# A change to a kernel

A Trainium2 kernel in raw Bass. Each change is traced through the code before it is run; then its result is given, and at the end why.

## The inputs

From the reference program:

~~~python
D_MODEL = 1024
BATCH = 1
SEQ = 256
DEPTH = 2
CHUNK = 64
N_MIXERS = 3
ALPHA = (2.0 * DEPTH) ** 0.25
BETA = (8.0 * DEPTH) ** -0.25
LN_EPS = 1e-5
RMS_EPS = 1e-6
SC_WIDTH = 3
MLA_HEADS = 8
QK_NOPE = 128
QK_ROPE = 64
V_HEAD = 128
Q_LORA = 3 * D_MODEL // 8
KV_LORA = D_MODEL // 4
ROPE_THETA = 10000.0
Q_BLOCK = 128
CONF_WIDTH = 31
D_FF = 4 * D_MODEL
N_A = len(range(0, DEPTH, N_MIXERS))
N_B = len(range(1, DEPTH, N_MIXERS))
N_C = len(range(2, DEPTH, N_MIXERS))
DEPTH_2 = 1
LEFT_CHUNKS = 8
BAND = LEFT_CHUNKS + 1
EPS = 1e-5
D_FF_2 = 2816
SSD_HEADS = 16
SSD_HEAD_DIM = 64
SSD_INNER = SSD_HEADS * SSD_HEAD_DIM
SSD_GROUPS = 2
SSD_STATE = 128
CONV_WIDTH = 4
CONV_DIM = SSD_INNER + 2 * SSD_GROUPS * SSD_STATE
ATT_HEADS = 8
ATT_HEAD_DIM = 64
ATT_INNER = ATT_HEADS * ATT_HEAD_DIM
MAX_REL = 256
MIX_WIDTH = SSD_INNER + ATT_INNER
PROJ_DIM = SSD_INNER + CONV_DIM + SSD_HEADS + 3 * ATT_INNER
_drawn_inputs = setup_inputs
def setup_inputs(seed=0):
    out = dict(first_inputs(seed))
    for name, value in second_inputs(seed + 1).items():
        if name != "x":
            out[name + "_2"] = value
    return out
def setup_inputs(seed=0):
    import zlib
    import numpy as np
    out = dict(_drawn_inputs(seed))
    spreads = {}
    factors = {'mla_g_q': 8.0,
     'mla_g_kv': 8.0,
     'ffn1_norm_2': 5.394,
     'mix_norm_2': 2.936,
     'conv_b_2': 15.315,
     'ssd_norm_2': 27.529,
     'rel_bias_2': 26.563,
     'ffn2_norm_2': 23.028,
     'final_norm_2': 22.773,
     'd_skip_2': 46.108}
    for name, (base, spread) in spreads.items():
        noise = np.random.default_rng([zlib.crc32(name.encode()), seed]).standard_normal(out[name].shape)
        drawn = base * np.exp(spread * noise) if base else spread * noise
        out[name] = __import__('jax').numpy.asarray(drawn.astype(out[name].dtype))
    for name, factor in factors.items():
        out[name] = (out[name] * factor).astype(out[name].dtype)
    return out
~~~

## The kernel

This version passes the check below. Parts that the changes do not touch are left out, as marked.

~~~python
from contextlib import ExitStack
import numpy as np
import concourse.bass as bass
from concourse import mybir
F32 = mybir.dt.float32
F32R = mybir.dt.float32r
BF16 = mybir.dt.bfloat16
ACT = mybir.ActivationFunctionType
ALU = mybir.AluOpType
AX_X = mybir.AxisListType.X
P = 128
TOKENS = 256
TILES = TOKENS // P
D = 1024
KD = D // P
HALF = 512
# ... lines 17 to 29 left out
NOPE, ROPE, Q_LORA, KV_LORA = 128, 64, 384, 256
KQ, KKV = Q_LORA // P, KV_LORA // P
QK_SCALE = float(NOPE + ROPE) ** -0.5
# ... lines 33 to 39 left out
Z0, XBC0, DT0 = 0, SSD_INNER, SSD_INNER + XBC
Q0 = DT0 + SSD_HEADS
K0, V0 = Q0 + ATT_INNER, Q0 + 2 * ATT_INNER
MASKED = -1.0e30
HIDDEN = 1.0e30
SC_TAPS, XBC_TAPS = 3, 4
# ... lines 46 to 53 stand in the diff
    c[:, C_ID:C_ID + P] = np.eye(P)
# ... lines 55 to 67 stand in the diff
    SG_CHUNKS = D_FF_2 // CHUNK_F
    SC_CHUNKS = D // CHUNK_F
    N_SC = 4 * SC_CHUNKS
    N_FF = 2 * FF_CHUNKS
    N_MLA = 4 + 4 + 2 + 4
    N_SG = 3 * SG_CHUNKS
# ... lines 74 to 78 left out
    S_MLA = S_FF[0] + N_FF
# ... lines 80 to 86 left out
    DQ, KV, UQ, UK, UV, WO = S_MLA, S_MLA + 2, S_MLA + 4, S_MLA + 8, S_MLA + 9, S_MLA + 10
    UQ_COLS = 2 * (NOPE + ROPE)
    KV_COLS = KV_LORA + 2 * ROPE
# ... lines 90 to 93 left out
    for m in range(UQ, UQ + 4):
        width[m], loads[m] = KQ * UQ_COLS, 4
# ... lines 96 to 104 left out
    with ExitStack() as ctx:
# ... lines 106 to 116 left out
        hh = sb("hh", [P, 2 * CT, TOKENS], F32R)
        hl = sb("hl", [P, 2 * CT, TOKENS], F32R)
# ... lines 119 to 121 left out
        tmp_d = sb("tmp_d", [P, HALF])
# ... lines 123 to 125 left out
        cst = sb("cst", [P, C_ALL])
        rows = sb("rows", [ROWS, P])
# ... lines 128 to 134 left out
        rstd = sb("rstd", [P, 4])
        sumsq = sb("sumsq", [P, 4])
        half_neg = sb("half_neg", [P, 1])
        mean_sq = sb("mean_sq", [P, TILES, 2])
        rms_part = sb("rms_part", [P, 3])
        rms_dev = sb("rms_dev", [P, TILES])
        arena = sb("arena", [P, 10368])
        acc = ctx.enter_context(nc.psum_tensor("acc", [P, 4, HALF], F32))
        up_banks = ctx.enter_context(nc.psum_tensor("up", [P, 4, HALF], F32))
        up = [up_banks[:, i, :] for i in range(4)]
# ... lines 145 to 151 stand in the diff
        def take(n, *dims):
            a = arena[:, at[0]:at[0] + n]
            at[0] += n
            if len(dims) == 2:
                a = a.rearrange("p (a b) -> p a b", a=dims[0])
            return a
        q_nope = take(HEADS * TOKENS, HEADS, TOKENS)
        k_nope = take(HEADS * TOKENS, HEADS, TOKENS)
# ... lines 160 to 165 stand in the diff
        v_a = normed
        b_sum = (arena[:, 0:HALF], arena[:, HALF:2 * HALF])
        h_sum = arena[:, 2 * HALF:3 * HALF]
        latent_q = normed[:, 0, 0:2 * Q_LORA].rearrange("p (t n) -> p t n", t=TILES)
        latent_kv = normed[:, 1, 0:2 * KV_LORA].rearrange("p (t n) -> p t n", t=TILES)
        at[0] = 0
        bc_t = take(4 * TOKENS, 4, TOKENS)
        xs_t = take(8 * TOKENS, 8, TOKENS)
        hankel = xs_t
        q_b = take(4 * TOKENS, 4, TOKENS)
        k_b = take(4 * TOKENS, 4, TOKENS)
        v_b = take(TILES * HALF, TILES, HALF)
        xdt = take(TILES * D, TILES, D)
        xdt_end = take(D)
        cb_diag = take(4 * P, 4, P)
        cb_off = take(2 * P, 2, P)
        k_pads = (k_b, gain[:, :].rearrange("p (a b) -> p a b", a=4))
        prob_b = arena[:, 0:2 * 384].rearrange("p (a b) -> p a b", a=2)
        dt_work = take(10 * 32, 10, 32)
        a_row = take(SSD_HEADS)
        dtb_row = take(SSD_HEADS)
        dskip_row = take(SSD_HEADS)
# ... lines 188 to 200 left out
        hi_done, lo_done, slab_used = sem("hi_done"), sem("lo_done"), sem("slab_used")
        act_step, dve_step, pool_step = sem("act_step"), sem("dve_step"), sem("pool_step")
        cols_turned, pool_ready, rms_taken = sem("cols_turned"), sem("pool_ready"), sem("rms_taken")
        class Sems:
            def __init__(self, part, names):
                self.s = {n: sem(f"{part}_{n}") for n in names.split()}
            def __getitem__(self, n):
                return self.s[n]
        NORMS = 8
        norm = [Sems(f"norm{b}", "rows rstd tok" + " stat" * (b <= 4) + " resid squares" * (b >= 4)) if b else None for b in range(NORMS)]
        turned, operand_high, operand_low, acc_part, seeded = (
            sem("turned"), sem("operand_high"), sem("operand_low"), sem("acc_part"), sem("seeded"))
        fresh = Sems("fresh", "sum act hidden turned hi")
# ... lines 214 to 220 stand in the diff
                        "y_sum z_gate y_gated sumsq rstd y_n y_ps_t y_hi y_lo gate")
        def up_view(w):
            return w.rearrange("(k p) n -> p k n", p=P)
        def up_chunks(w):
            return w.rearrange("(k p) (c f) -> p k c f", p=P, f=CHUNK_F)
# ... lines 226 to 246 left out
        latent_parts = ((hh, hl), (hh, hl), (xh, xl))
        def rope_queries(h):
            return hh[:, h // 2, h % 2 * P:(h % 2 + 1) * P]
        rope_high = ((slice(0, ROPE), 0), (slice(ROPE, P), 1))
        late_queries = slice(P, TOKENS)
        rope_keys, rope_key_rest = hl[:, 0, :], (hl[:, 1, :], hl[:, 2, :])
# ... lines 253 to 260 left out
        def _(sp):
            def load(m, dst, src):
                sp.dma_start(dst, src).then_inc(landed[m % RING], 16)
# ... lines 264 to 266 left out
            sp.dma_start(cst[:, 0:C_TRI], consts[:, 0:C_TRI]).then_inc(ident_landed, 16)
# ... lines 268 to 401 left out
        def _(pool):
            steps = [0]
            def then(ins):
                steps[0] += 1
                ins.then_inc(pool_step, 1)
                pool.wait_ge(pool_step, steps[0])
            nc.gpsimd.memset(zeros[:, :], 0.0).then_inc(pool_ready, 1)
            then(nc.gpsimd.memset(mask_row[:, :], 0.0))
            nc.gpsimd.memset(mask_row[0:1, 0:ATTN_CHUNK], HIDDEN).then_inc(pool_ready, 1)
            nc.gpsimd.memset(mask_ones[:, :, :], 1.0).then_inc(pool_ready, 1)
            then(nc.gpsimd.memset(half_neg[:, :], -0.5))
            pool.wait_ge(pool_ready, 3)
            then(nc.gpsimd.memset(k_rot[ROPE:P, 0, :], 0.0))
            then(nc.gpsimd.memset(k_rot[0:ROPE, 1, :], 0.0))
            pool.sem_inc(pool_ready, 1)
            pool.wait_ge(landed[0], 16)
            pool.dma_start(cst[:, C_TRI:], consts[:, C_TRI:]).then_inc(const_landed, 16)
            pool.dma_start(rows[ROW_SC:ROW_XBC, :], t["sc_conv_w"][0].rearrange("k (f p) -> (k f) p", p=P))\
                .then_inc(const_landed, 16)
            pool.dma_start(rows[ROW_XBC:ROW_XBC_B, :], t["conv_w_2"][0].rearrange("k (f p) -> (k f) p", p=P))\
                .then_inc(const_landed, 16)
            pool.dma_start(rows[ROW_XBC_B:ROWS, :], t["conv_b_2"][0].rearrange("(f p) -> f p", p=P))\
                .then_inc(const_landed, 16)
            def norm_rows(b, *pairs):
                for dst, v, n in pairs:
                    pool.dma_start(dst, spread(v, n)).then_inc(norm[b]["rows"], 16)
            def root(dst, src, eps):
                n = dst.shape[-1]
                then(nc.gpsimd.tensor_scalar(dst, src, eps, None, ALU.add))
                return nc.gpsimd.tensor_tensor(dst, dst, half_neg[:, :].to_broadcast([P, n]), ALU.pow)
            def layer_norm_root(b, tiles=range(TILES)):
                for tile in tiles:
                    pool.wait_ge(norm[b]["stat"], tile + 1)
                    root(rstd[:, tile:tile + 1], mean_var[:, tile, 1:2], LN_EPS).then_inc(norm[b]["rstd"], 1)
# ... lines 436 to 440 left out
            layer_norm_root(2)
            pool.dma_start(g_q, spread(t["mla_g_q"][0], Q_LORA)).then_inc(mla["rows"], 16)
            pool.dma_start(g_kv, spread(t["mla_g_kv"][0], KV_LORA)).then_inc(mla["rows"], 16)
            pool.wait_ge(norm[2]["tok"], 2 * TILES)
            norm_rows(3, (gain[:, :], t["ln_mix_g"][1], D), (bias[:, :], t["ln_mix_b"][1], D))
# ... lines 446 to 451 stand in the diff
                      (gain2[:, :], t["ffn1_norm_2"][0], D))
            def rms_root(b, eps=RMS_EPS, tiles=range(TILES)):
                for tile in tiles:
                    r = rstd[:, 2 + tile:3 + tile]
                    pool.wait_ge(norm[b]["squares"], 2 * tile + 1)
                    then(nc.gpsimd.tensor_scalar(r, mean_sq[:, tile, 0:1], eps, None, ALU.add))
                    pool.wait_ge(norm[b]["squares"], 2 * tile + 2)
                    then(nc.gpsimd.tensor_tensor(r, r, mean_sq[:, tile, 1:2], ALU.add))
                    nc.gpsimd.tensor_tensor(r, r, half_neg[:, :], ALU.pow).then_inc(norm[b]["rstd"], 1)
# ... lines 461 to 463 left out
            pool.dma_start(gain2[:, :], spread(t["ssd_norm_2"][0], D)).then_inc(hy["rows"], 16)
            rms_root(5, 4.0 * RMS_EPS)
            pool.dma_start(a_row, spread(t["a_log_2"][0], SSD_HEADS)).then_inc(hy["rows"], 16)
            pool.dma_start(dtb_row, spread(t["dt_bias_2"][0], SSD_HEADS)).then_inc(hy["rows"], 16)
            pool.dma_start(dskip_row, spread(t["d_skip_2"][0], SSD_HEADS)).then_inc(hy["rows"], 16)
            pool.wait_ge(norm[5]["tok"], 2 * TILES)
            then(nc.gpsimd.memset(k_pads[0][ATT_HD:P, :, :], 0.0))
            nc.gpsimd.memset(k_pads[1][0:ATT_HD, :, :], 0.0).then_inc(pool_ready, 1)
            pool.wait_ge(hy["rows"], 64)
            pool.wait_ge(hy["cum_rows"], 1)
            pool.dma_start(cum_kept, rows[0:TILES * SSD_HEADS, :]).then_inc(hy["cum_kept"], 16)
            for g in range(4):
# ... lines 476 to 478 left out
                nc.gpsimd.tensor_tensor(y, y, per_head(dskip_row[:, 8 * h:8 * h + 8]), ALU.mult).then_inc(hy["y_skip"], 1)
# ... lines 480 to 495 left out
            for tile in range(TILES):
                pool.wait_ge(hy["sumsq"], tile + 1)
                root(rstd[:, tile:tile + 1], sumsq[:, 2 + tile:3 + tile], RMS_EPS).then_inc(hy["rstd"], 1)
# ... lines 499 to 502 left out
        def _(act):
            steps = [0]
            def then(ins):
                steps[0] += 1
                ins.then_inc(act_step, 1)
                act.wait_ge(act_step, steps[0])
            def copy(dst, src, **kw):
                return nc.scalar.activation(dst, src, ACT.Copy, **kw)
# ... lines 511 to 521 left out
            def operand_hi(b, tiles=range(TILES)):
                for tile in tiles:
                    for h in range(2):
                        g = 2 * tile + h
                        act.wait_ge(turned, 4 * b + g + 1)
# ... lines 527 to 535 left out
            def acc_squares(b, last, parts):
                for n in parts:
# ... lines 538 to 576 left out
            for c in range(SC_CHUNKS):
# ... lines 578 to 611 left out
                copy(hh[:, CT * (c % 2):CT * (c % 2) + CT, :],
                     tmp_d[:, :].rearrange("p (f n) -> p f n", f=CT)).then_inc(sc["y_hi"], 1)
# ... lines 614 to 621 left out
            def first_chunks(n, s, k, func, src_ready, factor):
# ... lines 623 to 633 left out
                for tile in range(TILES):
                    act.wait_ge(fresh["turned"], TILES * n + tile + 1)
# ... lines 636 to 640 left out
            def mlp_part(i, b):
# ... lines 642 to 668 left out
                hidden_hi(hh[:, 0:CT, :])
# ... lines 670 to 675 left out
            def glu_part(i, b):
# ... lines 677 to 681 left out
                def hidden_hi(dst):
                    copy(dst, pair(tmp_d[:, :])).then_inc(q["hidden_hi"], 1)
                def end_hidden_hi():
                    copy(end_hi, tmp_d[:, :].rearrange("p (k n) -> p k n", k=2 * CT)).then_inc(q["hidden_hi"], 1)
# ... lines 686 to 691 left out
                def chunk(off, c, j, rounded):
# ... lines 693 to 698 left out
                    hidden_hi(hh[:, CT * par:CT * par + CT, :])
# ... lines 700 to 719 left out
                hidden_hi(hh[:, CT:2 * CT, :])
# ... lines 721 to 739 left out
            def latent_hi(g, k, n):
                act.wait_ge(mla["turned"], g + 1)
                copy(latent_parts[g][0][:, k:k + n, :],
                     latent_bank[g][:, 0:n * TOKENS].rearrange("p (k n) -> p k n", k=n)).then_inc(mla["t_hi"], 1)
            act.wait_ge(slab_used, DQ + 2)
            for tile in range(TILES):
                nc.scalar.activation((tmp_a, tmp_b)[tile][:, 0:Q_LORA],
                                     acc[:, 2 * tile, 0:Q_LORA], ACT.Square, scale=float(Q_LORA) ** -0.5,
                                     accum_out=sumsq[:, tile:tile + 1]).then_inc(mla["sumsq"], 1)
            round_slab(DQ + RING)
            round_slab(DQ + 1 + RING)
            for tile in range(TILES):
# ... lines 752 to 758 stand in the diff
            act.wait_ge(slab_used, KV + 2)
            copy(pe_raw[:, 0, :], up[3][:, 0:TOKENS]).then_inc(mla["pe"], 1)
            round_slab(KV + RING)
# ... lines 762 to 771 stand in the diff
                    round_slab(UQ + j + RING)
            round_slab(UQ + 2 + RING)
            for j in range(4):
# ... lines 775 to 781 stand in the diff
                    .then_inc(mla["k_out"], 1)
            def attention(i, scale, maxima, prob, s_tile, t_bank, o_hi, o_tiles):
                q = att[i]
                def exps(h):
                    act.wait_ge(q["negmax"], maxima * (h + 1))
                    if h >= 2:
                        act.wait_ge(q["turned"], h - 1)
# ... lines 789 to 795 left out
                def turned_out(g):
                    act.wait_ge(q["turned"], g + 1)
# ... lines 798 to 800 left out
                def output(g):
                    act.wait_ge(q["o_ps"], g + 1)
                    dst, src = o_tiles(g)
                    copy(o_hi(dst), src).then_inc(q["o_hi"], 1)
                return exps, turned_out, output
            def rope_parts_hi():
                for half, i in rope_high:
                    copy(hh[half, :, i * P:(i + 1) * P], q_rot[half, :, late_queries]).then_inc(mla["t_hi"], 1)
                for half, i in rope_high:
                    copy(rope_keys[half], k_rot[half, i, :]).then_inc(mla["t_hi"], 1)
                for half, i in rope_high:
                    copy(rope_key_rest[1 - i][half], k_rot[half, 1 - i, :]).then_inc(mla["t_hi"], 1)
            exps_a, turned_a, output_a = attention(0, -1.0, 2, prob_a, lambda h: up[h % 2], up[2],
                                                   lambda d: xh[d[0], d[1], :], mla_out)
            for h in range(HEADS + 3):
# ... lines 816 to 823 left out
                if h == 1:
                    act.wait_ge(slab_used, UV + 1)
                    copy(v_a[:, 0, :].rearrange("p (h n) -> p h n", h=2), acc[:, 0:2, :]).then_inc(mla["values"], 1)
                if 2 <= h <= 5:
                    act.wait_ge(mla["values"], TILES)
# ... lines 829 to 870 left out
            act.wait_ge(hy["rows"], 64)
# ... lines 872 to 893 left out
            def keys_queries(j):
                act.wait_ge(slab_used, HQK + j + 1)
                part = slice(CT * (j % 2), CT * (j % 2) + CT)
                src = up[2 + j % 2][:, :].rearrange("p (f n) -> p f n", f=CT)
                if j < 2:
                    copy(q_b[:, part, :], src, scale=float(ATT_HD) ** -0.5).then_inc(hy["qk_out"], 1)
                else:
                    copy(k_pads[0][half_rows(0), part, :], src[half_rows(0)])
                    copy(k_pads[1][half_rows(1), part, :], src[half_rows(1)]).then_inc(hy["qk_out"], 1)
# ... lines 903 to 953 left out
            for tile in range(TILES):
                act.wait_ge(hy["y_gated"], 1 + tile)
                nc.scalar.activation(z_gate[tile][:, :], y_tok[:, tile, :], ACT.Square, scale=float(D) ** -0.5,
                                     accum_out=sumsq[:, 2 + tile:3 + tile]).then_inc(hy["sumsq"], 1)
# ... lines 958 to 979 left out
            act.wait_ge(norm[7]["rstd"], 2)
            copy(x_tok[:, 1, 0:HALF], x_tok[:, 1, 0:HALF], scale=rstd[:, 3:4]).then_inc(norm[7]["resid"], 1)
        @block.vector
        def _(dve):
            steps = [0]
            vec = nc.vector
            def then(ins):
                steps[0] += 1
                ins.then_inc(dve_step, 1)
                dve.wait_ge(dve_step, steps[0])
# ... lines 990 to 1021 left out
            def layer_norm(b, last, rows_landed, ready, behind_first=None, before_sum=None, behind_sum=None, roots=(1, 2)):
                for tile in range(TILES):
# ... lines 1024 to 1034 left out
                    dve.wait_ge(norm[b]["rows"], rows_landed)
# ... lines 1036 to 1040 left out
                    dve.wait_ge(norm[b]["rstd"], roots[tile])
                    for c in HALVES:
                        vec.scalar_tensor_tensor(x[:, c], x[:, c], rstd[:, tile:tile + 1], bias[:, c],
                                                 ALU.mult, ALU.add).then_inc(norm[b][ready], 1)
# ... lines 1045 to 1053 left out
            def rms_root(b, tile):
                dve.wait_ge(rms_taken, (TILES if b == 7 else 0) + tile + 1)
                vec.reciprocal(rstd[:, 2 + tile:3 + tile], rms_dev[:, tile:tile + 1]).then_inc(norm[b]["rstd"], 1)
            def rms_norm(b, row, roots, rows_landed, tiles=range(TILES), of_acc=False):
                for tile in tiles:
                    dve.wait_ge(norm[b]["rstd"], roots[tile])
                    dve.wait_ge(norm[b]["rows"], rows_landed)
                    if b == 5:
                        dve.wait_ge(norm[b]["resid"], 2 * tile + 2)
                    for h, c in enumerate(HALVES):
                        src = acc[:, 2 * tile + h, :] if of_acc else x_tok[:, tile, c]
                        vec.scalar_tensor_tensor(normed[:, tile, c], src, rstd[:, 2 + tile:3 + tile],
                                                 row[:, c], ALU.mult, ALU.mult).then_inc(norm[b]["tok"], 1)
# ... lines 1067 to 1078 left out
            for c in range(SC_CHUNKS):
# ... lines 1080 to 1085 left out
                if c:
                    part_sum(c, 2, h_sum)
                    dve.wait_ge(sc["summed"], 3 * c)
                    vec.tensor_tensor(tmp_b[:, :], h_sum, tmp_a[:, :], ALU.mult).then_inc(sc["ch_made"], 1)
                else:
                    dve.wait_ge(slab_used, m + 3)
                    dve.wait_ge(sc["copied"], 3)
                    vec.tensor_tensor(tmp_b[:, :], up[2][:, :], tmp_a[:, :], ALU.mult).then_inc(sc["ch_made"], 1)
# ... lines 1094 to 1102 left out
                vec.tensor_tensor(tmp_d[:, :], b_sum[c % 2], tmp_c[:, :], ALU.mult).then_inc(sc["y_made"], 1)
# ... lines 1104 to 1106 left out
                rest(hl[:, CT * (c % 2):CT * (c % 2) + CT, :], tmp_d[:, :].rearrange("p (f n) -> p f n", f=CT),
                     hh[:, CT * (c % 2):CT * (c % 2) + CT, :]).then_inc(sc["chunk"], 1)
# ... lines 1109 to 1123 left out
            def first_chunks(n, s, k, both, ready):
                split_slab(s + 2)
                for tile in range(TILES):
# ... lines 1127 to 1129 left out
                    vec.tensor_tensor((tmp_c, tmp_d)[tile][:, 0:k * P], a, b, ALU.mult).then_inc(fresh["hidden"], 1)
                    split_slab(s + 3 + tile)
                for tile in range(TILES):
                    dve.wait_ge(fresh["hi"], TILES * n + tile + 1)
                    rest(hl[:, 0:k, tile * P:(tile + 1) * P], up[2 + tile][:, 0:k * P].rearrange("p (f n) -> p f n", f=k),
                         hh[:, 0:k, tile * P:(tile + 1) * P]).then_inc(ready, 1)
                split_slab(s + 5)
            def mlp_part(i):
                s, q, before = S_FF[i], mlp, i * (FF_CHUNKS - 2)
                def squared(c, par):
# ... lines 1140 to 1142 left out
                    vec.scalar_tensor_tensor(tmp_c[:, :], tmp_b[:, :], 0.0, tmp_b[:, :], ALU.max, ALU.mult)\
# ... lines 1144 to 1168 left out
            def glu_part(i):
# ... lines 1170 to 1173 left out
                def gated(c):
                    dve.wait_ge(q["gate"], c)
                    dve.wait_ge(q["summed"], 2 * c)
                    vec.tensor_tensor(tmp_d[:, :], tmp_b[:, :], tmp_c[:, :], ALU.mult).then_inc(q["hidden"], 1)
# ... lines 1178 to 1180 left out
                def chunk(c, j, split):
# ... lines 1182 to 1187 left out
                    hidden_lo(par, tmp_d).then_inc(q["chunk"], 1)
# ... lines 1189 to 1205 left out
                end_rest(tmp_d).then_inc(q["chunk"], 1)
# ... lines 1207 to 1214 left out
            split_slab(S_MLA + 3)
            dve.wait_ge(mla["rows"], 32)
            dve.wait_ge(mla["rstd"], 1)
            for tile in range(TILES):
                vec.scalar_tensor_tensor(latent_q[:, tile, :], acc[:, 2 * tile, 0:Q_LORA], rstd[:, tile:tile + 1], g_q,
                                         ALU.mult, ALU.mult).then_inc(mla["latent"], 1)
# ... lines 1221 to 1231 stand in the diff
                high, low = latent_parts[g]
                dve.wait_ge(mla["t_hi"], g + 1)
                rest(low[:, k:k + n, :], latent_bank[g][:, 0:n * TOKENS].rearrange("p (k n) -> p k n", k=n),
                     high[:, k:k + n, :]).then_inc(mla["t_lo"], 1)
            latent_rest(0, 0, 2)
            latent_rest(1, 2, 1)
            for tile in range(TILES):
                dve.wait_ge(mla["rstd"], 2 + tile)
                vec.scalar_tensor_tensor(latent_kv[:, tile, :], acc[:, 2 * tile + 1, 0:KV_LORA],
                                         rstd[:, 2 + tile:3 + tile], g_kv, ALU.mult, ALU.mult)\
                    .then_inc(mla["latent"], 1)
            split_slab(KV + RING)
            split_slab(KV + 1 + RING)
            latent_rest(2, KQ, 2)
            rotate(0, [(k_rot[c, i, :], c) for i, c in enumerate((slice(0, ROPE), slice(ROPE, P)))])
            for j in range(4):
                if j < 2:
                    split_slab(UQ + j + RING)
                if j == 3:
                    split_slab(UQ + 2 + RING)
                rotate(j + 1, [(q_rot[:, j, :], slice(0, P))])
            split_slab(UQ + 3 + RING)
# ... lines 1254 to 1257 left out
            def biased(h, S):
                if h >= 2:
                    dve.wait_ge(att[1]["turned"], h - 1)
# ... lines 1261 to 1265 left out
                then(ins)
                vec.tensor_scalar(head_max[:, 1, h, :], head_max[:, 0, h, :], -1.0, None, ALU.mult)\
                    .then_inc(att[1]["negmax"], 1)
            def attention(i, prob, s_bank, row_max, o_part, o_lo, o_hi):
                q = att[i]
                def scaled(g):
                    dve.wait_ge(q["probs"], 2 * g + 2)
                    then(vec.reciprocal(head_sum[:, 1, g, :], head_sum[:, 0, g, :]))
                    for a, b, n in ((0, P, 0), (P, 384, 1)):
                        vec.tensor_scalar(prob[:, g % 2, a:b], prob[:, g % 2, a:b], head_sum[:, 1, g, n:n + 1], None,
                                          ALU.mult).then_inc(q["normed"], 1)
# ... lines 1277 to 1279 left out
                def output(g):
                    dve.wait_ge(q["o_hi"], g + 1)
                    dst, src = o_part(g)
                    rest(o_lo(dst), src, o_hi(dst)).then_inc(q["o_lo"], 1)
                return scaled, maxima, output
            def rope_parts_lo():
                for (half, i), (other, _) in zip(rope_high, rope_high[::-1]):
                    dve.wait_ge(mla["t_hi"], 4 + i)
                    rest(hh[other, :, i * P:(i + 1) * P], q_rot[half, :, late_queries], hh[half, :, i * P:(i + 1) * P])\
                        .then_inc(mla["t_lo"], 1)
                for half, i in rope_high:
                    dve.wait_ge(mla["t_hi"], 6 + i)
                    rest(rope_key_rest[i][half], k_rot[half, i, :], rope_keys[half]).then_inc(mla["t_lo"], 1)
            scaled_a, maxima_a, output_a = attention(0, prob_a, up[0:2], smallest, mla_out, lambda d: xl[d[0], d[1], :],
                                                     lambda d: xh[d[0], d[1], :])
            for h in range(HEADS + 3):
# ... lines 1296 to 1303 left out
                if h == 1:
                    rope_parts_lo()
                    dve.wait_ge(slab_used, UV + 1)
                    vec.tensor_copy(halves(v_a[:, 1, :]), acc[:, 2:4, :]).then_inc(mla["values"], 1)
# ... lines 1308 to 1339 left out
            dve.wait_ge(hy["rows"], 64)
# ... lines 1341 to 1362 left out
            vec.tensor_scalar(adt, minus_adt, -1.0, None, ALU.mult).then_inc(hy["adt"], 1)
# ... lines 1364 to 1386 left out
            def dt_rows(tile):
                for h in range(2):
# ... lines 1389 to 1391 left out
                    vec.tensor_tensor(heads(xdt[:, tile, h * HALF:(h + 1) * HALF]), heads(acc[:, g, :]),
                                      per_head(dt[:, hd:hd + 8]), ALU.mult).then_inc(hy["xdt"], 1)
# ... lines 1394 to 1396 left out
            vec.tensor_tensor(heads(xdt_end, SSD_HEADS), heads(xdt[:, 0, :], SSD_HEADS),
                              per_head(dt_work[:, 7, 0:SSD_HEADS], SSD_HEADS), ALU.mult).then_inc(hy["cb"], 1)
# ... lines 1399 to 1414 left out
            for g in range(SSD_GROUPS):
                y = y_tok[:, 1, g * HALF:(g + 1) * HALF]
                vec.tensor_tensor(y, y, (tmp_c, tmp_d)[g][:, :], ALU.add).then_inc(hy["y_sum"], 1)
# ... lines 1418 to 1426 left out
            for p in range(4):
# ... lines 1428 to 1442 left out
                for n in (2 * p, 2 * p + 1):
# ... lines 1444 to 1446 left out
                    vec.tensor_tensor(w, w, cb, ALU.mult).then_inc(hy["seg_w"], 1)
# ... lines 1448 to 1457 left out
            for tile in range(TILES):
# ... lines 1459 to 1461 left out
                vec.tensor_tensor(y, y, z_gate[tile][:, :], ALU.mult).then_inc(hy["y_gated"], 1)
                if tile == 0:
                    output_b(HEADS - 1)
            for tile in range(TILES):
                y = y_tok[:, tile, :]
                dve.wait_ge(hy["rstd"], tile + 1)
# ... lines 1468 to 1493 left out
            vec.tensor_tensor(x_tok[:, 1, HALVES[0]], acc[:, 2, :], gain[:, HALVES[0]], ALU.mult).then_inc(norm[7]["resid"], 1)
            rms_root(7, 1)
            dve.wait_ge(norm[7]["rstd"], 2)
# ... lines 1497 to 1499 left out
        def _(pe):
            mm = nc.tensor.matmul
            def weights(m, off=0):
                pe.wait_ge(lo_done, off + (m + 1))
            def up_block(dst, m, col, step, k_tiles, x_tile=0, w_tile=0, first=True, last=True, parts=(xh, xl)):
                high, low = parts
                for k in range(k_tiles):
                    c = (w_tile + k) * step + col
                    w_h = weight_hi[:, m % RING, c:c + P]
                    w_l = weight_lo[:, m % RING, c:c + P]
                    mm(dst, w_h, high[:, x_tile + k, :], start=first and k == 0, stop=False)
                    mm(dst, w_h, low[:, x_tile + k, :], start=False, stop=False)
                    ins = mm(dst, w_l, high[:, x_tile + k, :], start=False, stop=last and k == k_tiles - 1)
                return ins
# ... lines 1514 to 1600 left out
            def turn_tile(b, src, tile):
                if b == 0:
                    pe.wait_ge(x_landed[tile], 16)
                for h in range(2):
# ... lines 1605 to 1609 left out
                    ins.then_inc(turned, 1)
# ... lines 1611 to 1617 left out
            for c in range(SC_CHUNKS):
                if c == 0:
# ... lines 1620 to 1622 left out
                    nc.tensor.transpose(up[3][:, 0:ROWS], rows[:, :], ident[0:ROWS, 0:ROWS]).then_inc(cols_turned, 1)
# ... lines 1624 to 1671 left out
            def first_chunks(n, b, src, s, k, ready):
# ... lines 1673 to 1675 left out
                def turn_hidden():
                    for tile in range(TILES):
                        pe.wait_ge(fresh["hidden"], TILES * n + tile + 1)
                        for f in range(k):
                            c = slice(f * P, (f + 1) * P)
                            ins = nc.tensor.transpose(up[2 + tile][:, c], (tmp_c, tmp_d)[tile][:, c], ident)
                        ins.then_inc(fresh["turned"], 1)
# ... lines 1683 to 1687 left out
            def mlp_part(i, b, src, at, turn):
                s, q, before = S_FF[i], mlp, i * FF_CHUNKS
                first_chunks(i, b - 1, src, s, 4, (q["chunk"], before + 2))
# ... lines 1691 to 1705 left out
                last_products(b, CT, [(m + 2 + n, *rows, lambda c=before + FF_CHUNKS - 2 + n: pe.wait_ge(q["chunk"], c))
                                      for n, rows in enumerate((hidden(1), hidden(0), end_hidden()))], at, turn)
            def glu_part(i, b, src, at=None, turn=None):
                s, q, before, sums = S_SG[i], glu, i * (SG_CHUNKS + 1), 2 * i * (SG_CHUNKS - 1)
                first_chunks(2 + i, b - 1, src, s, CT, (q["chunk"], before + 2))
# ... lines 1711 to 1734 left out
                last_products(b, CT, [(m + 3 + n, *rows, lambda c=before + SG_CHUNKS - 1 + n: pe.wait_ge(q["chunk"], c))
                                      for n, rows in enumerate((hidden(0), hidden(1), end_hidden()))], at, turn)
# ... lines 1737 to 1751 left out
            def turn_latent(g):
                pe.wait_ge(mla["latent"], TILES if g < 2 else 2 * TILES)
                blocks = (((0, 0), (0, 1), (1, 0), (1, 1)), ((2, 0), (2, 1)), ((0, 0), (0, 1), (1, 0), (1, 1)))[g]
                src = latent_kv if g == 2 else latent_q
                for n, (k, tile) in enumerate(blocks):
                    ins = nc.tensor.transpose(latent_bank[g][:, n * P:(n + 1) * P], src[:, tile, k * P:(k + 1) * P], ident)
                ins.then_inc(mla["turned"], 1)
            for tile in range(TILES):
                for j in range(2):
                    weights(KV + j)
                    if tile and j:
# ... lines 1763 to 1789 stand in the diff
                if j < 2:
# ... lines 1791 to 1799 stand in the diff
                    if h >= 2:
                        pe.wait_ge(q[scores_read], per_head_read * (h - 1))
                    S = s_bank[h % 2]
                    score(h, 0, S[:, 0:P])
                    ins = score(h, 1, S[:, P:384])
                    (masks(S) if masks else ins).then_inc(q["scores"], 1)
                def turn_probs(g):
# ... lines 1807 to 1811 left out
                    ins.then_inc(q["turned"], 1)
                def outputs(g):
# ... lines 1814 to 1817 left out
                    mm(o, v(0, g), prob_t[:, g % 2, 0:TOKENS], start=True, stop=False, skip_group_check=True)
                    mm(o[:, P:TOKENS], v(1, g), prob_t[:, g % 2, TOKENS:384], start=False, stop=True,
# ... lines 1820 to 1824 left out
                        scores(g + 2)
                    if between:
                        between()
                    if g:
                        outputs(g - 1)
# ... lines 1830 to 1835 stand in the diff
                        pe.wait_ge(mla["t_hi"], 9)
                        pe.wait_ge(mla["t_lo"], 7)
                    mm(dst, rope_queries(h), rope_keys, start=False, stop=False, skip_group_check=True)
                    mm(dst, rope_queries(h), rope_key_rest[h % 2], start=False, stop=False, skip_group_check=True)
                else:
                    mm(dst, q_rot[:, h // 2, queries], k_rot[:, h % 2, keys], start=False, stop=False, skip_group_check=True)
            def mla_masks(S):
                ends = S.rearrange("p (t n) -> p t n", t=TILES)[:, :, P - ATTN_CHUNK:P]
                return mm(ends, mask_row[:, :], mask_ones[:, :, :], start=False, stop=True, skip_group_check=True)
            def latent_rows(c):
                return (lambda j, cut: xh[:, CT * c + j, cut]), (lambda j, cut: xl[:, CT * c + j, cut])
# ... lines 1847 to 1853 stand in the diff
            scores(0)
            scores(1)
            weights(UV)
            for k in range(KKV):
                for tile in range(TILES):
                    cut = slice(tile * P, (tile + 1) * P)
                    c = [slice(k * D + h * HALF, k * D + (h + 1) * HALF) for h in range(2)]
                    ins = token_block([acc[:, 2 * tile + h, :] for h in range(2)],
                                      xh[:, KQ + k, cut], xl[:, KQ + k, cut],
# ... lines 1863 to 1865 left out
            def values_ready():
                pe.wait_ge(mla["values"], TILES)
# ... lines 1868 to 1877 left out
            pe.wait_ge(mla["k_out"], 4)
            for g in range(HEADS + 1):
                if g == 1:
                    step(g, values_ready)
                elif g == 6:
                    step(g, first_rows)
                elif g == 8:
# ... lines 1885 to 1896 left out
            for j in range(6):
# ... lines 1898 to 1901 left out
                if j == 3:
                    pe.wait_ge(hy["adt"], 1)
                    pe.wait_ge(hy["v_out"], 2 * TILES)
                    mm(acc[0:TILES * SSD_HEADS, 2, P:2 * P], dt_work[:, 8, :], tri, start=True, stop=True)
                    mm(acc[:, 2, 32:32 + SSD_HEADS], after, adt_tile(0), start=True, stop=True)
                    mm(acc[:, 2, 32 + SSD_HEADS:64], tri, adt_tile(1), start=True, stop=True)
                    mm(acc[:, 2, 64:64 + SSD_HEADS], tri, adt_tile(0), start=True, stop=True).then_inc(hy["cum_ps"], 1)
# ... lines 1909 to 1928 left out
            for g in range(SSD_GROUPS):
                mm(up[g][:, 0:TOKENS], bc_t[:, g, 0:P], bc_t[:, 2 + g, :], start=True, stop=True)
                mm(up[g][:, TOKENS:384], bc_t[:, g, P:TOKENS], bc_t[:, 2 + g, P:TOKENS], start=True, stop=True)\
# ... lines 1932 to 1936 left out
            for g in range(SSD_GROUPS):
                mm(acc[:, g, :], cb_off[:, g, :], xdt_end[:, g * HALF:(g + 1) * HALF], start=True, stop=True)\
# ... lines 1939 to 2043 left out
~~~

## The check

Each version is built for the chip and then run in the instruction-level simulator with its race detector on. The run must end, and the outputs must be finite and agree with the reference within bounds. A version can fail by a data race, a semaphore race, a deadlock, NaN or inf, wrong values, a read of memory that it has not written, or a refusal by the build. The simulator fills memory that was never written with NaN and refuses most reads of bytes that still belong to an earlier tile.

## Change 1, to the kernel above

~~~diff
--- before.py
+++ after.py
@@ -46,8 +46,8 @@
 XT = XBC // P
 ROW_SC, ROW_XBC, ROW_XBC_B = 0, SC_TAPS * KD, SC_TAPS * KD + XBC_TAPS * XT
 ROWS = ROW_XBC_B + XT
-C_ID, C_TRI, C_AFTER, C_SWAP, C_COS, C_SIN = 0, 128, 256, 384, 512, 768
-C_ALL = 1024
+C_ID, C_TRI, C_AFTER, C_COS, C_SIN = 0, 128, 256, 384, 640
+C_ALL = 896
 def shape_constants():
     c = np.zeros((P, C_ALL), np.float32)
     i = np.arange(P)
@@ -55,13 +55,10 @@
     c[:, C_TRI:C_TRI + P] = i[:, None] <= i[None, :]
     c[:, C_AFTER:C_AFTER + P] = i[:, None] > i[None, :]
     h = ROPE // 2
-    for d in range(P):
-        src, sign = (d + h, -1.0) if d % ROPE < h else (d - h, 1.0)
-        c[src, C_SWAP + d] = sign
     inv = np.float32(10000.0) ** (-np.arange(0, ROPE, 2, dtype=np.float32) / np.float32(ROPE))
     ang = np.arange(TOKENS, dtype=np.float32)[None, :] * inv[i % h][:, None]
     c[:, C_COS:C_COS + TOKENS] = np.cos(ang)
-    c[:, C_SIN:C_SIN + TOKENS] = np.sin(ang)
+    c[:, C_SIN:C_SIN + TOKENS] = np.where(i[:, None] % ROPE < h, -1.0, 1.0) * np.sin(ang)
     return c
 def two_blocks(nc, t, consts, out):
     FF_CHUNKS = D_FF // CHUNK_F
@@ -145,7 +142,6 @@
         ident = cst[:, C_ID:C_ID + P]
         tri = cst[:, C_TRI:C_TRI + P]
         after = cst[:, C_AFTER:C_AFTER + P]
-        swap = cst[:, C_SWAP:C_SWAP + P]
         cos = cst[:, C_COS:C_COS + TOKENS]
         sin = cst[:, C_SIN:C_SIN + TOKENS]
         at = [0]
@@ -160,6 +156,7 @@
         q_rot = take(4 * TOKENS, 4, TOKENS)
         k_rot = take(2 * TOKENS, 2, TOKENS)
         pe_raw = take(2 * TOKENS, 2, TOKENS)
+        pe_partner = take(2 * TOKENS, 2, TOKENS)
         g_q = take(Q_LORA)
         g_kv = take(KV_LORA)
         prob_a = take(2 * 384, 2, 384)
@@ -214,7 +211,7 @@
         sc = Sems("sc", "copied summed ch_made conv0 y_made y_hi chunk")
         mlp = Sems("mlp", "small_out summed squared hidden_hi chunk")
         glu = Sems("glu", "small_out summed gate hidden hidden_hi chunk")
-        mla = Sems("mla", "rows latent_ps sumsq rstd latent turned t_hi t_lo pe q_out swapped rotated k_ps k_out values")
+        mla = Sems("mla", "rows product_ps sumsq rstd latent turned t_hi t_lo pe q_out swapped0 swapped1 rotated k_out values")
         att = [Sems(f"att{i}", "scores negmax probs normed turned t_out o_ps o_hi o_lo") for i in range(2)]
         hy = Sems("hy", "rows tap0 conv xbc dt_abs dt_exp adt qk_out v_out cum_ps cum_out cum_rows cum_kept cum_wide0 cum_wide1 decays "
                         "xs_ps xs_out y_skip xdt hank bias_ready cb_ps cb_act cb seg exp seg_w y_ps off_ps off_taken "
@@ -446,6 +443,14 @@
             for n, (c, k) in enumerate(((slice(0, 2), 2), (slice(2, 3), 3), (slice(3, 4), 4))):
                 pool.wait_ge(mla["sumsq"], k)
                 root(rstd[:, c], sumsq[:, c], MLA_EPS).then_inc(mla["rstd"], 1)
+            for r in range(5):
+                pool.wait_ge(mla["pe"], r + 1)
+                if r >= 2:
+                    pool.wait_ge(mla["rotated"], r)
+                for q in range(4):
+                    dst, src = 32 * q, 32 * (q ^ 1)
+                    pool.dma_start(pe_partner[dst:dst + 32, r % 2, :], pe_raw[src:src + 32, r % 2, :])\
+                        .then_inc(mla[f"swapped{r % 2}"], 16)
             layer_norm_root(3)
             pool.wait_ge(norm[3]["tok"], 2 * TILES)
             norm_rows(4, (gain[:, :], t["ln_ff_g"][1], D), (bias[:, :], t["ln_ff_b"][1], D),
@@ -752,7 +757,7 @@
                 if tile:
                     latent_hi(0, 0, 2)
                     latent_hi(1, 2, 1)
-                act.wait_ge(mla["latent_ps"], 1 + tile)
+                act.wait_ge(mla["product_ps"], 1 + tile)
                 nc.scalar.activation((tmp_c, tmp_d)[tile][:, 0:KV_LORA], acc[:, 2 * tile + 1, 0:KV_LORA], ACT.Square,
                                      scale=float(KV_LORA) ** -0.5, accum_out=sumsq[:, 2 + tile:3 + tile])\
                     .then_inc(mla["sumsq"], 1)
@@ -762,10 +767,11 @@
             round_slab(KV + 1 + RING)
             latent_hi(2, KQ, 2)
             for j in range(4):
-                act.wait_ge(slab_used, UQ + j + 1)
+                act.wait_ge(mla["product_ps"], TILES + j + 1)
                 if j:
                     act.wait_ge(mla["rotated"], j + 1)
                 copy(pe_raw[:, (j + 1) % 2, :], up[2 + j % 2][:, 0:TOKENS], scale=-QK_SCALE).then_inc(mla["pe"], 1)
+                act.wait_ge(slab_used, UQ + j + 1)
                 copy(q_nope[:, 2 * j:2 * j + 2, :], up[j % 2][:, :].rearrange("p (h n) -> p h n", h=2), scale=-QK_SCALE)\
                     .then_inc(mla["q_out"], 1)
                 if j < 2:
@@ -775,7 +781,7 @@
                 if j == 2:
                     round_slab(UQ + 3 + RING)
                 if j < 3:
-                    act.wait_ge(mla["k_ps"], j + 1)
+                    act.wait_ge(mla["product_ps"], TILES + 4 + j + 1)
                 else:
                     act.wait_ge(slab_used, UK + 1)
                 copy(k_nope[:, 2 * j:2 * j + 2, :], up[j][:, :].rearrange("p (h n) -> p h n", h=2))\
@@ -1221,11 +1227,11 @@
             split_slab(DQ + RING)
             split_slab(DQ + 1 + RING)
             def rotate(r, parts):
-                dve.wait_ge(mla["swapped"], r + 1)
+                dve.wait_ge(mla[f"swapped{r % 2}"], 64 * (r // 2 + 1))
                 if r >= 1:
                     dve.wait_ge(mla["rotated"], r + 1)
                 vec.tensor_tensor(tmp_c[:, 0:TOKENS], pe_raw[:, r % 2, :], cos, ALU.mult)
-                then(vec.tensor_tensor(tmp_d[:, 0:TOKENS], acc[:, 3, 0:TOKENS], sin, ALU.mult))
+                then(vec.tensor_tensor(tmp_d[:, 0:TOKENS], pe_partner[:, r % 2, :], sin, ALU.mult))
                 for dst, half in parts:
                     vec.tensor_tensor(dst, tmp_c[half, 0:TOKENS], tmp_d[half, 0:TOKENS], ALU.add).then_inc(mla["rotated"], 1)
             def latent_rest(g, k, n):
@@ -1763,27 +1769,23 @@
                         turn_latent(0)
                         turn_latent(1)
                     ins = key_latent(j, tile)
-                ins.then_inc(mla["latent_ps"], 1)
+                ins.then_inc(mla["product_ps"], 1)
             for j in range(2):
                 up_block(up[3][:, 0:TOKENS], KV + j, KV_LORA, KV_COLS, 4, 4 * j, 0, j == 0, j == 1)\
                     .then_inc(slab_used, 1)
-            def partner(r):
-                pe.wait_ge(mla["pe"], r + 1)
-                if r:
-                    pe.wait_ge(mla["rotated"], r + 1)
-                mm(acc[:, 3, 0:TOKENS], swap, pe_raw[:, r % 2, :], start=True, stop=True).then_inc(mla["swapped"], 1)
             pe.wait_ge(mla["t_lo"], 2)
             for j in range(4):
                 weights(UQ + j)
-                if j >= 2:
+                if j == 1:
+                    pe.wait_ge(mla["pe"], 1)
+                elif j >= 2:
                     pe.wait_ge(mla["q_out"], j - 1)
+                up_block(up[2 + j % 2][:, 0:TOKENS], UQ + j, 2 * NOPE, UQ_COLS, KQ, parts=(hh, hl)).then_inc(mla["product_ps"], 1)
                 for f in range(2):
-                    up_block(up[j % 2][:, f * TOKENS:(f + 1) * TOKENS], UQ + j, f * NOPE, UQ_COLS, KQ, parts=(hh, hl))
-                up_block(up[2 + j % 2][:, 0:TOKENS], UQ + j, 2 * NOPE, UQ_COLS, KQ, parts=(hh, hl)).then_inc(slab_used, 1)
+                    ins = up_block(up[j % 2][:, f * TOKENS:(f + 1) * TOKENS], UQ + j, f * NOPE, UQ_COLS, KQ, parts=(hh, hl))
+                ins.then_inc(slab_used, 1)
                 if j == 0:
                     turn_latent(2)
-                if j < 3:
-                    partner(j)
             weights(UK)
             pe.wait_ge(mla["t_lo"], 3)
             for j in range(4):
@@ -1791,9 +1793,7 @@
                     pe.wait_ge(mla["q_out"], 3 + j)
                 for f in range(2):
                     ins = up_block(up[j][:, f * TOKENS:(f + 1) * TOKENS], UK, (2 * j + f) * NOPE, D, KKV, KQ)
-                ins.then_inc(mla["k_ps"] if j < 3 else slab_used, 1)
-                if j < 2:
-                    partner(3 + j)
+                ins.then_inc(mla["product_ps"] if j < 3 else slab_used, 1)
             def attention(i, score, scores_read, per_head_read, prob, v, s_bank, t_bank, o_dst, o_banks, own_banks=HEADS, masks=None):
                 q = att[i]
                 def scores(h):
@@ -1830,6 +1830,8 @@
                 return scores, step
             def mla_score(h, tile, dst):
                 queries, keys = slice(tile * P, (tile + 1) * P), slice(0, (tile + 1) * P)
+                if h >= 2 and h % 2 == 0 and tile == 0:
+                    pe.wait_ge(mla["rotated"], 3 + h // 2)
                 mm(dst, q_nope[:, h, queries], k_nope[:, h, keys], start=tile == 0, stop=False, skip_group_check=True)
                 if tile and h >= 2:
                     if h == 2:
@@ -1847,7 +1849,7 @@
             def heads_out(c):
                 pe.wait_ge(att[0]["o_lo"], CT * c + 2)
             pe.wait_ge(pool_ready, 4)
-            pe.wait_ge(mla["rotated"], 6)
+            pe.wait_ge(mla["rotated"], 3)
             pe.wait_ge(mla["k_out"], 2)
             scores, step = attention(0, mla_score, "probs", 2, prob_a, lambda kt, h: v_a[:, kt, h * P:(h + 1) * P], up[0:2], up[2],
                                      lambda h: mla_out(h)[1], 1, HEADS - 2, mla_masks)
~~~

### Trace

1. The hunks in order.
   - Constants: the swap matrix goes, cos and sin move to columns 384 and 640, and sin takes a sign.
   - Views: `swap` goes, and `pe_partner` (2 x 256 columns of `arena`) is inserted before `g_q`, `g_kv`, `prob_a`.
   - Semaphores: `latent_ps`, `swapped`, `k_ps` become `product_ps`, `swapped0`, `swapped1`.
   - Pool: five rounds of four partition-moving DMAs.
   - ACT: waits renamed; the rope copy now waits on `product_ps`, and the `slab_used` wait moves behind it.
   - DVE: `rotate` reads `pe_partner` instead of `acc[:, 3]`.
   - PE: `partner` is removed, the rope block is issued before the two nope blocks, and the `pe` wait is at j == 1.
   - PE scores: the `rotated` wait falls from 6 to 3, with later waits per head pair.

2. Arithmetic of the swap. The old matrix gave row d `-x[d+32]` when d % 64 < 32 and `+x[d-32]` otherwise. The new rounds copy `src = 32 * (q ^ 1)` to `dst = 32 * q`: rows 0-31 from 32-63, 32-63 from 0-31, 64-95 from 96-127, 96-127 from 64-95. The sign is now in `np.where(i[:, None] % ROPE < h, -1.0, 1.0)`, the same halves. The products are identical.
   The columns 384+256 = 640 and 640+256 = 896 = `C_ALL` fit, and `C_TRI` is unchanged, so the two-part load still covers everything.

3. Did DVE learn that cos and sin had landed only through PE's read of `swap`? `rows` arrives under the same `const_landed`, with four DMAs on it. PE transposes `rows` in the first short-convolution chunk and increments `cols_turned`. The exact wait is left out, but only the full 64 proves those rows landed. DVE's later work depends on PE's products, so the constants are ordered long before `rotate(0)`.

4. Arena layout in columns: `q_nope` 0-2048, `k_nope` to 4096, `q_rot` to 5120, `k_rot` to 5632, `pe_raw` to 6144, `pe_partner` to 6656, `g_q` to 7040, `g_kv` to 7296, `prob_a` to 8064. The limit is 10368. The second layout starts from `at[0] = 0` and is unmoved; `xdt` (6144-8192) covered the old `g_q` to `prob_a` and covers the new ones too. `b_sum` and `h_sum` stop at 1536. No printed access meets the shifted bytes early. The semaphore names stay 15 in `mla`.

5. Pool rounds. `pe` counts 1 for the keys and then one per query block. Round r waits for `pe` r+1, so slot r % 2 of `pe_raw` is written.
   - Round 0: no reuse wait; 4 x 16 = 64 on `swapped0`. DVE `rotate(0)` waits 64.
   - Round 1: 64 on `swapped1`, and `rotate(1)` waits 64.
   - Round 2: waits `rotated` 2. `rotate(0)` makes two increments, so it is finished, and its 64-wait has passed. The new total is 128, matching `64 * (2 // 2 + 1)`.
   - Round 3: waits `rotated` 3 = `rotate(1)` finished; `swapped1` reaches 128.
   - Round 4: waits `rotated` 4 = `rotate(2)` finished; `swapped0` reaches 192.
   Can a partial set of DMAs satisfy a wait? The Trainium skill warns that DMAs sharing a semaphore may complete in pieces, and an intermediate value proves nothing. Here each threshold is the full sum of everything issued so far on that semaphore, and the next set is issued only after the wait has been met. Two semaphores by parity give that. No wait has alternative increments.

6. Reuse of the slots. `pe_partner` slot 0 is rewritten in round 2 only after `rotate(0)`'s adds, which follow the `then` on the partner product. For `pe_raw`, ACT at j = 1 writes slot 0 after `rotated` 2, j = 2 writes slot 1 after 3, j = 3 writes slot 0 after 4. Each of those rotates had waited for the DMAs that read that slot, so both readers are done. At j = 0 slot 1 has no previous reader. DVE's own direct read of `pe_raw` is ordered by ACT to `pe` to Pool to DMA to `swapped`. The operands are 32 rows by 256 contiguous fp32 words, SBUF to SBUF, without a cast, and dim 0 alone moves partitions; legal on the Pool queue.

7. `product_ps`. All increments come from PE: two for the key latents, four for the rope blocks, three for UK. ACT waits 1, 2; then 3, 4, 5, 6; then 7, 8, 9. The last UK block uses `slab_used`. MATMULs complete in program order, by the Trainium skill, so the counts identify the blocks. `slab_used` still rises once per UQ slab, now on the last nope matmul, after every read of that slab.

8. PSUM banks with the new order.
   - j = 0 writes `up[2]`, then `up[0]`, behind `t_lo` 2, the same set as before the reorder.
   - j = 1 writes `up[3]`, which held the keys; the added `pe` 1 wait proves ACT's copy.
   - j = 2 writes `up[2]`, `up[0]` behind `q_out` 1. ACT is a strict FIFO and its rope copy precedes that copy, so both reads are done.
   - j = 3 uses `up[3]`, `up[1]` behind `q_out` 2.
   - UK: `up[0]` behind `q_out` 3 and `up[1]` behind 4; `up[2]` and `up[3]` were read by rope copies preceding those.
   ACT reads `up[2]` early while PE writes `up[0]`: different banks. The definition of `latent_bank` is left out; its use keeps the `t_lo` 3 wait, and the j = 1 banks already followed `turn_latent(2)` with no wait on its readers.
   `acc[:, 3]` is last read by the latent normalisation, and `turn_latent(2)` waits `latent` 4 before UV writes it. The removed `partner` waits are not needed there.

9. Is there a cycle? Pool reaches the rounds after the four `sumsq`. Round 4 needs ACT j = 3, which needs `rotated` 4, thus round 2, which needs ACT j = 1. DVE's `split_slab(UQ + RING)` precedes `rotate(1)` and needs ACT's j = 0 rounding; `split_slab(UQ + 1 + RING)` precedes `rotate(2)` and needs j = 1. `split_slab(UQ + 2 + RING)` precedes `rotate(4)`, and ACT rounds it after its loop without a wait on `rotate(4)`. PE now waits less. Pool's next task, norm 3, follows the attention. The chain always moves on.

10. Scores. `rotated` 3 means `k_rot` both halves and `q_rot[:, 0]`: heads 0 and 1. Before head 2, 4, 6 the waits are 4, 5, 6, which are `rotate(2)`, `rotate(3)`, `rotate(4)`, writing `q_rot[:, 1..3]`. The odd head follows its even one. The wait sits before tile 0, so tile 1 is covered.

11. Who else leaned on PE's wait for 6? `rope_parts_hi` on ACT reads the `late_queries` columns of all four blocks of `q_rot`. Its call line is left out. DVE issues every `negmax` after `rotate(4)` in its FIFO, so an ACT call behind `negmax` is still ordered. Before `negmax`, the old code gave ACT at most `rotated` 5 through `k_ps`, so such a call needed its own wait. A call relying solely on `slab_used` UV would lose its order, but no printed line shows one, and `exps` for an earlier head naturally comes first. Head 2's late tile still waits `t_hi` 9 and `t_lo` 7.

12. Weighing. Nothing printed fails. The riskiest new access is the repeated DMA into `pe_partner`, closed by `pool.wait_ge(mla["rotated"], r)` together with the parity semaphores. The residual risk is in the left-out call of `rope_parts_hi` and left-out arena views. The forecast is that the version passes.

Verdict before the run: it passes the check (chance of passing: 88 in 100).

### Result

The version passed the check. It also gave the right result on a Trainium2 chip.

## Why change 1 passed

A near version failed with a data race:

~~~text
PsumBankConflict: PSUM bank conflict (core 0): PE WRITE(up) and the earlier Activation READ(up) both use PSUM bank 7, partitions 0-31, and nothing orders them: the earlier instruction is Activation instruction #138 and engine PE is only synchronized with Activation instructions through #137.
Prior Instruction I-1032 : ACT Activation wait:S[slab_used]>=52 out=[dt.float32@arena_set+5632:[[10368, 128], [1, 256]]] in=[dt.float32@up_set+1536:[[2048, 128], [1, 256]], 0, 1, 0] func=ActivationFunctionType.Copy  update:S[mla_pe]++1
[cut]
~~~

From that version to this one:

~~~diff
--- before.py
+++ after.py
@@ -1777,5 +1777,7 @@
             for j in range(4):
                 weights(UQ + j)
-                if j >= 2:
+                if j == 1:
+                    pe.wait_ge(mla["pe"], 1)
+                elif j >= 2:
                     pe.wait_ge(mla["q_out"], j - 1)
                 up_block(up[2 + j % 2][:, 0:TOKENS], UQ + j, 2 * NOPE, UQ_COLS, KQ, parts=(hh, hl)).then_inc(mla["product_ps"], 1)
~~~

The easiest place to break is PE's reuse of `up[3]`. The key products go into `up[3][:, 0:TOKENS]`, and ACT reads them with `copy(pe_raw[:, 0, :], up[3][:, 0:TOKENS])`, which increments `mla["pe"]`. At j = 1 PE now writes the rope block into `up[2 + j % 2]`, the same `up[3]`. The removed `partner(0)` ran at j = 0 and held `pe.wait_ge(mla["pe"], r + 1)`, so it ordered that write behind ACT's copy before the change. With `partner` gone, `if j == 1: pe.wait_ge(mla["pe"], 1)` does this.

The near version lacks only that branch. Its message names a PE write and an ACT read in PSUM bank 7. I-1032 waits for `slab_used`, reads `up_set+1536` (3 x 512, so `up[3]`), writes `arena_set+5632` (the start of `pe_raw`) and increments `mla_pe`: the key copy. PE was synchronized only through ACT instruction #137, and the copy is #138. The deciding rule comes from the message: a PE write and an ACT read of one bank and partitions need an order. The PSUM page states the same rule for the chip.

The trace in hindsight. The forecast was right. Step 8 decided it: "the added `pe` 1 wait proves ACT's copy" is the line whose absence made the near version fail. Recounted: `pe_partner` ends at 6656 and `prob_a` at 8064; `swapped0` reaches 64, 128, 192 and `swapped1` 64, 128; `product_ps` totals 2 + 4 + 3 = 9. Step 3 rests on a left-out wait for the constants, step 4 partly on left-out arena views, step 8 on the left-out `latent_bank`, and step 11 on the left-out call of `rope_parts_hi`. The pass settles those doubts for the simulator's run; the chip run gave the right result.

To carry over. When a change removes a PE block that held semaphore waits, check each later PE write to a PSUM bank that another engine read: the removed wait may have been the only order between them.
